# A change to a kernel

A Trainium2 kernel in raw Bass. Each change is traced through the code before it is run; then its result is given, and at the end why.

## The inputs

From the reference program:

~~~python
D_MODEL = 1024
BATCH = 1
SEQ = 2048
DEPTH = 2
CHUNK = 64
EPS = 1e-6
NEG_INF = -1e30
S5_WIDTH = D_MODEL // 2
S5_GROUP = 16
S5_GROUPS = S5_WIDTH // S5_GROUP
S5_STATE = 64
S5_DT_MIN = 1e-3
S5_DT_MAX = 1e-1
SWA_HEAD_DIM = 64
SWA_HEADS = (D_MODEL // 2) // SWA_HEAD_DIM
SWA_KV_HEADS = 2
SWA_GROUP = SWA_HEADS // SWA_KV_HEADS
SWA_WIDTH = SWA_HEADS * SWA_HEAD_DIM
SWA_KV_WIDTH = SWA_KV_HEADS * SWA_HEAD_DIM
SWA_WINDOW = 128
WIN_CHUNKS = SWA_WINDOW // CHUNK
KEY_BLOCK = WIN_CHUNKS * CHUNK
T5_BUCKETS = 32
T5_MAX_DIST = SWA_WINDOW
EVEN_IN = 2 * S5_WIDTH + 2 * SWA_WIDTH + 2 * SWA_KV_WIDTH
EVEN_MIX = S5_WIDTH + SWA_WIDTH
GLA_HEADS = 4
GLA_DK = D_MODEL // 8
GLA_DV = D_MODEL // 4
GLA_K_WIDTH = GLA_HEADS * GLA_DK
GLA_V_WIDTH = GLA_HEADS * GLA_DV
GLA_GATE_RANK = 16
GLA_TAU = 16.0
ODD_IN = 2 * GLA_K_WIDTH + 2 * GLA_V_WIDTH + GLA_GATE_RANK
ODD_MIX = GLA_V_WIDTH
N_EVEN = (DEPTH + 1) // 2
N_ODD = DEPTH // 2
~~~

The reference program's inputs, by name, type and shape:

~~~text
x: float32 [1, 2048, 1024]
norm_w: float32 [2, 1024]
final_norm: float32 [1024]
rel_bias_table: float32 [32, 8]
ev_w_in: float32 [1, 1024, 2304]
ev_w_out: float32 [1, 1024, 1024]
s5_lam_re: float32 [1, 32, 64]
s5_lam_im: float32 [1, 32, 64]
s5_log_dt: float32 [1, 32]
s5_b_re: float32 [1, 32, 64, 16]
s5_b_im: float32 [1, 32, 64, 16]
s5_c_re: float32 [1, 32, 16, 64]
s5_c_im: float32 [1, 32, 16, 64]
s5_d: float32 [1, 512]
s5_w_glu: float32 [1, 512, 512]
s5_b_glu: float32 [1, 512]
swa_sinks: float32 [1, 8]
od_w_in: float32 [1, 1024, 3088]
od_w_out: float32 [1, 1024, 1024]
gla_w_a2: float32 [1, 16, 512]
gla_b_a: float32 [1, 512]
gla_norm: float32 [1, 1024]
~~~

## The kernel

This version passes the check below. Parts that the changes do not touch are left out, as marked.

~~~python
import math
from collections import namedtuple
from contextlib import ExitStack
import numpy as np
import concourse.bass as bass
from concourse import mybir
F32 = mybir.dt.float32
F32R = mybir.dt.float32r
ALU = mybir.AluOpType
ACT = mybir.ActivationFunctionType
AX_X = mybir.AxisListType.X
ds = bass.ds
# ... lines 13 to 104 left out
class Gate:
    def __init__(self, nc, c, base, ht_hi_at, ht_lo_at):
# ... lines 107 to 117 left out
        (self.w_in, self.b_in, self.g_hi_done, self.gg_done, self.g_lo_done, self.w_hi_done, self.w_lo_done, self.half_b,
         self.am_done) = (c.sem("glu_" + n) for n in ("w_in", "b_in", "g_hi_done", "gg_done", "g_lo_done", "w_hi_done",
# ... lines 120 to 158 left out
def even_layer(nc, c, prm, scr, ht_hi, ht_lo, cst, base, glu, banks):
# ... lines 160 to 267 left out
    (made, nrow_in, ssq_done, var_done, rstd_done, xn_done, turned, hi_done, lo_done, w_hi_done, w_ready, acc_full,
     acc_free, th_done) = (c.sem(n) for n in (
        "made", "nrow_in", "ssq_done", "var_done", "rstd_done", "xn_done", "turned", "hi_done", "lo_done", "w_hi_done",
# ... lines 271 to 609 left out
    def scalar(act):
# ... lines 611 to 627 left out
        def split(g):
# ... lines 629 to 631 left out
            a.copy(w_hi[g % 2][:], raw_of(g)).then_inc(w_hi_done, 1)
# ... lines 633 to 741 left out
        for p in range(13, p_end):
# ... lines 743 to 777 left out
            if p == 141:
                act.wait_ge(glu.w_in, 16)
                a.copy(ht_hi[:, 4:8, cols(1)], glu.raw_lo[:, 4:8, cols(1)]).then_inc(glu.w_hi_done, 1)
# ... lines 781 to 795 left out
    def vector(dve):
# ... lines 797 to 921 left out
        def split(g):
            dve.wait_ge(w_hi_done, g + 1)
# ... lines 924 to 1007 left out
        for p in range(12, p_end):
# ... lines 1009 to 1051 left out
            if p == 142:
                dve.wait_ge(glu.w_hi_done, 1)
                d.tensor_tensor(ht_lo[:, 4:8, cols(1)], glu.raw_lo[:, 4:8, cols(1)], ht_hi.ap().bitcast(F32)[:, 4:8, cols(1)],
                                ALU.subtract).then_inc(glu.w_lo_done, 1)
            if p in (140, 143):
# ... lines 1057 to 1061 left out
                d.tensor_tensor(glu.g_lo[0][h][:], glu.first[h][:], glu.g_hi[0].ap().bitcast(F32)[:, 2 * h:2 * h + 2],
                                ALU.subtract).then_inc(glu.g_lo_done, 1)
# ... lines 1064 to 1200 left out
    carried = {
# ... lines 1202 to 1213 left out
        "w_hi_done": (w_hi_done, N_GRP), "w_ready": (w_ready, N_GRP), "acc_full": (acc_full, n_acc), "acc_free": (acc_free, n_acc),
# ... lines 1215 to 1223 left out
def gates_output_odd(nc, c, prm, scr, out, ht_hi, ht_lo, ht_hi_at, ht_lo_at, cst, base, glu, bank, carried, first_layer):
# ... lines 1225 to 1300 left out
    (w_hi_done, w_hi_done_0), (w_ready, w_ready_0), (acc_full, acc_full_0), (acc_free, acc_free_0), (x_in, x_in_0) = (
        carried[n] for n in ("w_hi_done", "w_ready", "acc_full", "acc_free", "x_in"))
# ... lines 1303 to 1310 left out
    g_hi_done, g_lo_done, wg_lo_done, half_b = glu.g_hi_done, glu.g_lo_done, glu.w_lo_done, glu.half_b
# ... lines 1312 to 1340 left out
    def sync(sp):
# ... lines 1342 to 1435 left out
        sp.wait_ge(g_lo_done, 2)
# ... lines 1437 to 1573 left out
    def scalar(act):
        s = nc.scalar
        def split_g(b, k):
            j, n = GLU_BUF[b], 4 * (b - 1) + k
            if n == 0:
# ... lines 1579 to 1581 left out
                act.wait_ge(g_lo_done, 2)
# ... lines 1583 to 1586 left out
            if n >= 2:
                act.wait_ge(g_lo_done, 2 + n - 1)
# ... lines 1589 to 1647 left out
        def split(g):
# ... lines 1649 to 1651 left out
            s.copy(w_hi[g % 2][:], w_raw[:, g % 2]).then_inc(w_hi_done, 1)
# ... lines 1653 to 1735 left out
    def vector(dve):
        v = nc.vector
        def split(g):
            dve.wait_ge(w_hi_done, w_hi_done_0 + g)
# ... lines 1740 to 1808 left out
        def lower_g(b, k):
# ... lines 1810 to 1812 left out
            v.tensor_tensor(g_lo[j][k // 2][:, k % 2], g_copy[n % 2], g_hi[j].ap().bitcast(F32)[:, k],
                            ALU.subtract).then_inc(g_lo_done, 1)
# ... lines 1815 to 1885 left out
            v.scalar_tensor_tensor(m_on[:, j], m_on[:, j], 0.5, m_sil[:, j], ALU.mult, ALU.mult).then_inc(mul_done, 1)
        def lower(t):
            j = t % 2
            dve.wait_ge(m_hi_done, m_hi_done_0 + t + 1)
            v.tensor_tensor(m_lo[j][:], m_on[:, j], m_hi[j].ap().bitcast(F32), ALU.subtract).then_inc(m_lo_done, 1)
        dve.wait_ge(prm_in, 176)
        for n in range(n_slots):
            m = pair_at(n)
            if n >= 1:
                evacuate(n - 1)
            for k in gates_at(n - 1):
                (gate_min if k % 2 else gate_log)(k)
            if is_pair(m - 1):
                advance(m - 1)
            if is_pair(m - 2):
                take(m - 2)
            if m + 2 >= 0 and (m + 2) % 2 == 0 and is_block((m + 2) // 2):
                prepare((m + 2) // 2)
            if n >= 1 and accs[n - 1][0] >= R0 and n < 99:
                silu(n - 1)
            if n % 4 == 1 and n // 4 + 1 < N_GRP:
                split(n // 4 + 1)
            if m + 3 >= 0 and (m + 3) % 2 == 0 and is_block((m + 3) // 2):
                cumulate((m + 3) // 2)
            if is_pair(m + 1):
                mask(m + 1)
            for k in gates_at(n):
                if k % 2 == 0:
                    gate_min(k)
            for k in gates_at(n - 1):
                if k % 2 == 1:
                    gate_log(k)
            if n == 98:
                gated(0)
            for k in WF_LOW_AT.get(n, ()):
                if k == 3:
                    lower(0)
                dve.wait_ge(wf_hi_done, wf_hi_done_0 + k + 1)
                v.scalar_tensor_tensor(wf_lo[:, k], wf_raw[:, k], wn[:, k:k + 1], wf_hi[:, k].bitcast(F32),
                                       ALU.mult, ALU.subtract).then_inc(wf_ready, 1)
            if n >= 99:
                silu(n - 1)
        gated(1)
        lower(1)
        dve.wait_ge(fn_in, fn_in_0 + 16)
        for t in range(NT):
            j = t % 2
            dve.wait_ge(xf_in[j], xf_in_0[j] + 16 * (t // 2 + 1))
            for q in range(2):
                dve.wait_ge(f_full, f_full_0 + 2 * t + q + 1)
                part = slice(q * BLK, (q + 1) * BLK)
                v.tensor_tensor(xt[:, j, part], facc[2 * j + q], xt[:, j, part], ALU.add).then_inc(x_done, 1)
            if t + 2 < NT:
                gated(t + 2)
                lower(t + 2)
            dve.wait_ge(f_rstd, f_rstd_0 + t + 1)
            for q in range(2):
                part = slice(q * BLK, (q + 1) * BLK)
                v.scalar_tensor_tensor(xt[:, j, part], xt[:, j, part], frstd[:, j:j + 1], fn[:, part], ALU.mult,
                                       ALU.mult).then_inc(y_done, 1)
    def tensor(pe):
        ident = cst["ident"]
        def products(n, k0):
            g, b = accs[n]
            t = slice(b * BLK, (b + 1) * BLK)
            j = g % 2
            for k in range(k0, k0 + KT // 2):
                for q, (w, h) in enumerate(((w_hi, ht_hi), (w_lo, ht_hi), (w_hi, ht_lo))):
                    mm = pe.matmul(acc[n % 4], w[j][:, k, :], h[:, k, t], start=(k == 0 and q == 0),
                                   stop=(k == KT - 1 and q == 2))
            return mm
        def low_products(n):
            g, b = accs[n]
            pe.wait_ge(to_lo, to_lo_0 + 8 * n + 8)
            for k in range(KT):
                for q, h in enumerate((ht_hi, ht_lo)):
                    mm = pe.matmul(acc[n][0:4 * RANK], w_low[:, k], h[:, k, cols(b)],
                                   start=(k == 0 and q == 0), stop=(k == KT - 1 and q == 1))
            return mm
        def gate_products(i):
# ... lines 1966 to 1972 stand in the diff
            if i >= 3:
# ... lines 1974 to 1981 stand in the diff
                                   stop=(k == 3 and r == 2))
            mm.then_inc(glu_full, 1)
        def out_products(m):
            j = m % 2
            t = slice(ORD[m] * P, (ORD[m] + 1) * P)
            if m % 4 == 0:
                pe.wait_ge(mix_lo_done, 4 * (ORD[m] // 4) + 4)
                pe.wait_ge(att_lo_done, m // 4 + 1)
            if m == 0:
                pe.wait_ge(g_lo_done, 2 + 12)
            if m == 1:
                pe.wait_ge(mix_lo_done, N_GLU)
            if m >= 2:
                pe.wait_ge(x1_done, x1_done_0 + 2 * m - 2)
            for k in range(KT):
                if m == 0:
                    pe.wait_ge(wo_lo_done, wo_lo_done_0 + k + 1)
                for r, (x, w) in enumerate(((ht_hi, wo_hi), (ht_lo, wo_hi), (ht_hi, wo_lo))):
                    for q in range(2):
                        mm = pe.matmul(out_acc[2 * j + q], x[:, k, t], w[k][:, q * BLK:(q + 1) * BLK],
                                       start=(k == 0 and r == 0), stop=(k == KT - 1 and r == 2))
                if m == NT - 1 and k == 2:
                    mm.then_inc(wo_free, 1)
            mm.then_inc(o_full, 1)
        def turn_out(m):
            pe.wait_ge(hn_done, hn_done_0 + m + 1)
            for h in range(2):
                if m:
                    pe.wait_ge(to_lo, to_lo_0 + 2 * m - 1 + h)
                else:
                    pe.wait_ge(mix_lo_done, N_GLU)
                for k in range(4):
                    mm = pe.transpose(pt[h][:, k], hn[:, (4 * h + k) * P:(4 * h + k + 1) * P], ident[:])
                mm.then_inc(o_turned, 1)
        def gates(b):
            if b == 0:
                pe.wait_ge(prm_in, 176)
                pe.wait_ge(acc_free, acc_free_0 + 4)
            else:
                pe.wait_ge(abs_done, 4 * b)
                pe.wait_ge(m_done, 4 * b)
            for h in range(GH):
                rows = slice(2 * RANK * h, 2 * RANK * (h + 1))
                pe.matmul(ps_z[h], w2[rows], low[rows, cols(b)], start=True, stop=True).then_inc(z_ps, 1)
        def first(m):
            i, p = divmod(m, 2)
            s, t = i % 2, slice(p * P, (p + 1) * P)
            if p == 0:
                pe.wait_ge(qk, qk_0 + (4 * (i + 1)))
                pe.wait_ge(s_parts, s_parts_0 + (4 * (i + 1)))
            if m >= 1:
                pe.wait_ge(kv_ready, kv_ready_0 + m)
                pe.wait_ge(att_ready, att_ready_0 + m)
            for q in range(2):
                pe.matmul(ps_att[:, q * CHUNK:(q + 1) * CHUNK], kk[:, s, p, q:q + 2].rearrange("p a t -> p (a t)"),
                          qg[:, s, p * P + q * CHUNK:p * P + (q + 1) * CHUNK], start=True, stop=True)
            pe.transpose(ps_kv[:, 0], ks[:, s, p].rearrange("p a t -> p (a t)"), ident[:])
            pe.transpose(ps_kv[:, 1], x4[:, s, 3, t], ident[:])
            pe.transpose(ps_kv[:, 2], x4[:, s, 4, t], ident[:]).then_inc(kv_done, 1)
        def second(m):
            i, p, j = m // 2, m % 2, m % 2
            values = kv[:, j, 1:3].rearrange("p a t -> p (a t)")
            pe.wait_ge(kv_ready, kv_ready_0 + m + 1)
            pe.wait_ge(att_ready, att_ready_0 + m + 1)
            if m >= 2:
                pe.wait_ge(on_ready, on_ready_0 + m - 1)
            if m >= 1:
                pe.wait_ge(state_ready, state_ready_0 + m)
            if m % PAIRS == 0:
                pe.matmul(ps_o[j], att[:, j], values, start=True, stop=True).then_inc(o_done, 1)
            else:
                pe.matmul(ps_o[j], att[:, j], values, start=True, stop=False)
                pe.matmul(ps_o[j], qs[:, i % 2, p].rearrange("p a t -> p (a t)"), state[:], start=False,
                          stop=True).then_inc(o_done, 1)
            pe.matmul(ps_s[j], kv[:, j, 0], values, start=True, stop=True).then_inc(st_done, 1)
        def third(m):
            j = m % 2
            pe.wait_ge(on_ready, on_ready_0 + m + 1)
            if m >= 1:
                pe.wait_ge(ot_done, ot_done_0 + m)
# ... lines 2062 to 2132 left out
        glu = Gate(nc, c, base, hi_at, lo_at)
# ... lines 2134 to 2178 left out
~~~

## The check

Each version is built for the chip and then run in the instruction-level simulator with its race detector on. The run must end, and the outputs must be finite and agree with the reference within bounds. A version can fail by a data race, a semaphore race, a deadlock, NaN or inf, wrong values, a read of memory that it has not written, or a refusal by the build. The simulator fills memory that was never written with NaN and refuses most reads of bytes that still belong to an earlier tile.

## Change 1, to the kernel above

~~~diff
--- before.py
+++ after.py
@@ -1966,7 +1966,7 @@
             b, q = divmod(i, 4)
             if i == 0:
                 pe.wait_ge(first_layer["g_ready"], NGRP)
-                pe.wait_ge(g_lo_done, 2)
+                pe.wait_ge(glu.w_hi_done, 1)
             if i == 1:
                 pe.wait_ge(first_layer["m_ready"], SEQ // CHUNK)
                 pe.wait_ge(wg_lo_done, 1)
@@ -1974,8 +1974,8 @@
                 pe.wait_ge(tanh_glu, i - 2)
             at_ = BLK + q * P
             for k in range(4):
-                if b and q == 0:
-                    pe.wait_ge(g_lo_done, 4 * b + k - 1)
+                if q == 0:
+                    pe.wait_ge(g_lo_done, 4 * b + k - 1 if b else k // 2 + 1)
                 g_k, g_rest = g_hi[GLU_BUF[b]][:, k], g_lo[GLU_BUF[b]][k // 2][:, k % 2]
                 for r, (w, x) in enumerate(((ht_hi, g_k), (ht_lo, g_k), (ht_hi, g_rest))):
                     mm = pe.matmul(glu_acc[i % 3], w[:, 4 + k, at_:at_ + P], x, start=(k == 0 and r == 0),
~~~

### Trace

1. The hunks.
 - Hunk 1, in `gate_products` at `i == 0`: `pe.wait_ge(g_lo_done, 2)` becomes `pe.wait_ge(glu.w_hi_done, 1)`.
 - Hunk 2: the wait before each k now runs for every `q == 0`, with value `4 * b + k - 1 if b else k // 2 + 1`.
 - Touched: semaphores `g_lo_done` and `glu.w_hi_done`; operands `ht_hi`, `ht_lo`, `g_hi[GLU_BUF[b]]`, `g_lo[GLU_BUF[b]]`; bank `glu_acc[0]`. No shape or allocation changes.

2. Wait values by hand.
 - i=0 (b=0, q=0): k=0 waits 1, k=1 waits 1, k=2 waits 2, k=3 waits 2.
 - i=1, 2, 3: q is not 0, so no wait; the value 2 was already met in i=0.
 - i=4 (b=1): k=0..3 waits 3, 4, 5, 6, as before.
 - A last block with b=3 gives 11, 12, 13, 14, also as before; 14 equals the `2 + 12` in `out_products`.
 - No value at b=0 exceeds the 2 that the old code awaited before the first product, and the later values are as before, so these waits add no deadlock.

3. Is `glu.w_hi_done` a real signal for the high weights? ACT at p=141 runs `a.copy(ht_hi[:, 4:8, cols(1)], glu.raw_lo[:, 4:8, cols(1)]).then_inc(glu.w_hi_done, 1)`. The matmul reads `w[:, 4 + k, at_:at_ + P]` with `at_ = BLK + q * P`, which lies inside `cols(1)`, chunks 4 to 7. The increment sits on the copy itself, so every high-weight read follows the write. In the printed code it is the only increment of this semaphore, and DVE waits on the same value 1. The local `w_hi_done` of the second layer is the carried one, but the diff names `glu.w_hi_done`, which is correct.

4. Are `g_hi` and `g_lo` of block 0 covered per half? DVE writes `glu.g_lo[0][h]` from `glu.g_hi[0]...[:, 2 * h:2 * h + 2]`, then increments `g_lo_done`, in the branch `if p in (140, 143)`. Taking the two trips as h=0 and then h=1 (the line setting h is left out), count 1 gives `g_lo[0][0]` and high chunks 0 and 1, while count 2 gives the other half. PE reads `g_lo[..][k // 2]`: k=0 and 1 use half 0, k=2 and 3 use half 1. That matches `k // 2 + 1`. DVE itself reads that high half, so its availability is implied if the omitted lines hold the `g_hi_done` wait.

5. Who orders the third operand, the low weights? The r=1 product uses `(ht_lo, g_k)`, so i=0, k=0 reads `ht_lo[:, 4, BLK:BLK + P]`. The writer is DVE at p=142: `d.tensor_tensor(ht_lo[:, 4:8, cols(1)], ...).then_inc(glu.w_lo_done, 1)`. In the second layer that semaphore is `wg_lo_done`, and PE's wait for it, `pe.wait_ge(wg_lo_done, 1)`, is under `if i == 1`, after all twelve products of i=0.

6. What protected i=0 before? DVE order is p=140 (`g_lo_done` to 1), p=142 (low weights), p=143 (`g_lo_done` to 2). The PSUM page of the Trainium skill calls VectorE's queue strict FIFO and says that engine-attached updates fire on completion. The old wait for 2 therefore came after the low-weight subtraction. The new wait at k=0 is for 1, signalled at p=140, two trips before that subtraction.

7. Does the new `glu.w_hi_done` wait close it? No: it is the precondition of the DVE subtraction (`dve.wait_ge(glu.w_hi_done, 1)`). When it reaches 1, DVE may be only starting the subtraction. With `g_lo_done` at 1, PE can load `ht_lo` chunks 4 and 5 for k=0 and k=1 while DVE writes them. From k=2 the value 2 restores the order, too late for the first two chunks.

8. Could the remaining wait, `first_layer["g_ready"]` at NGRP, cover it? Its increments are left out. Its name points to activations rather than this weight split, and no printed line places it after p=142. PE's earlier waits in the omitted schedule are also not visible; one on a DVE event after p=142 would hide the gap. Nothing printed supplies that.

9. Bank `glu_acc[0]`: the `g_ready` wait stays, and i=3 still waits `tanh_glu` at 1 for reuse. Whether the removed count 2 also guarded the bank's earlier owner depends on omitted lines; no fault is claimed there.

10. Weighing: counts, high weights and activation halves hold. The unordered pair is DVE's write of `ht_lo[:, 4:8, cols(1)]` at p=142 against PE's k=0 and k=1 stationary reads in `gate_products(0)`. Stale weights could also give wrong values, but the race detector should meet the overlap first. A data race is forecast, with doubt left only for unseen PE waits.

Verdict before the run: it fails with a data race (chance of passing: 14 in 100).

### Result

The version failed with a data race.

~~~text
RaceCondition: Single-core race (core 0)
WRITE(ht_lo) without proper synchronization with prior op READ(ht_lo) which is PE instruction #2371, but this WRITE is only synchronized with PE instructions through #2357.
Prior Instruction I-12713 :  PE Matmult out=[dt.float32@bank0_set:[[512, 128], [1, 512]]] in=[dt.float32r@glu_g_hi0_51_set:[[2048, 128], [1, 512]], dt.float32r@ht_lo_set+8704:[[16384, 128], [1, 128]]] start_tensor_calc=False stop_tensor_calc=False tile_size=(128, 128) tile_position=(0, 0) 
Current Instruction I-7592 : DVE TensorTensor wait:S[glu_w_hi_done]>=1 out=[dt.float32r@ht_lo_set+8704:[[16384, 128], [2048, 4], [1, 512]]] in=[dt.float32@ht_lo_raw_50_set+8704:[[16384, 128], [2048, 4], [1, 512]], dt.float32@ht_hi_set+8704:[[16384, 128], [2048, 4], [1, 512]]] op=AluOpType.subtract  update:S[glu_w_lo_done]++1
~~~

## Trying a fix

Steps 5 to 8 found it: PE #2371 is the k=0, r=1 product, since 8704 = 4·2048 + 512 in `ht_lo`; I-7592 is the p=142 subtraction, ordered only after PE #2357. The `wg_lo_done` wait moves from `i == 1` to `i == 0`.

~~~diff
--- before.py
+++ after.py
@@ -1968,7 +1968,7 @@
                 pe.wait_ge(first_layer["g_ready"], NGRP)
                 pe.wait_ge(glu.w_hi_done, 1)
+                pe.wait_ge(wg_lo_done, 1)
             if i == 1:
                 pe.wait_ge(first_layer["m_ready"], SEQ // CHUNK)
-                pe.wait_ge(wg_lo_done, 1)
             if i >= 3:
                 pe.wait_ge(tanh_glu, i - 2)
~~~

The increment of `wg_lo_done` sits on the racing subtraction, so every read of the low weights now follows it. Later products keep that order through PE's queue. The old wait for `g_lo_done` at 2 came later still, so no new cycle should arise. What remains is an unseen DVE access at p=143 that the old wait ordered; the k=2 wait covers the second half. That risk is small. Chance of passing: 91 in 100.

The patched version passed the check.

The pass confirms that the low-weight wait orders the pair; the patched version was not run on a chip. It cures the fault and keeps the per-k waits. The kept `pe.wait_ge(glu.w_hi_done, 1)` is now implied, since the subtraction waits for the same count. Given up is the overlap of the first high-weight product with that subtraction; keeping the `glu.w_hi_done` wait and placing the `wg_lo_done` wait just before the `ht_lo` product at k=0 should keep it (not run).

## Why change 1 failed

The deciding rule, from the architecture page of the Trainium skill, is that engines are ordered only by semaphores. Before the change `pe.wait_ge(g_lo_done, 2)` protected the read only because VectorE's queue puts the subtraction at p=142 ahead of the instruction that raises the count to 2. A chip could multiply stale or half-written low weights, so harm is possible there (not run).

The trace in hindsight. The forecast was right. Steps 5 to 7 decided it, and they hold. The result settles the doubt of step 8: neither `g_ready` nor any unseen PE wait orders the pair. Step 4 took the mapping of p = 140 and 143 to halves 0 and 1 from left-out lines, and step 6 rests on the same order of counts. Step 9 left the bank's earlier owner open; the patched version also lacks the count-2 wait before the first product, and its pass shows no fault there in the simulator.

To carry over. When one wait is replaced by an earlier or smaller one, list every operand, read or written, of every instruction behind it up to the point where another wait restores the old order. Here the first product reads no low weights; the second does. Check that each conflicting access by another engine is still ordered, including those covered only through the producer's queue order.
